# A change to a kernel

A Trainium2 kernel in raw Bass. Each change is traced through the code before it is run; then its result is given, and at the end why.

## The inputs

From the reference program:

~~~python
D_MODEL = 2048
BATCH = 1
SEQ = 512
DEPTH = 1
GRID_W = 64
CTX_LEN = 256
MLA_HEADS = 6
MLA_NOPE = 128
MLA_ROPE = 64
MLA_V = 128
MLA_Q_LORA = 512
MLA_KV_LORA = 256
ML_HEADS = 4
ML_DH = 192
ML_CHUNK = 64
ML_CONV = 3
NA_HEADS = 4
NA_DH = 128
NA_KR = 8
NA_KC = 16
D_FF = 256 * ((8 * D_MODEL // 3 + 255) // 256)
FFN_CONV = 3
ROPE_BASE = 10000.0
EPS = 1e-6
Q_BLOCK = 128
N_MOD = 6
MLA_W = MLA_HEADS * MLA_V
ML_W = ML_HEADS * ML_DH
NA_W = NA_HEADS * NA_DH
D_MIX = MLA_W + ML_W + NA_W
IN_SIZES = (MLA_Q_LORA, MLA_KV_LORA, MLA_ROPE, ML_W, ML_W, ML_W, ML_W, 2 * ML_HEADS, 2 * ML_HEADS, NA_W, NA_W, NA_W)
D_IN = sum(IN_SIZES)
IN_OFFSETS = tuple(sum(IN_SIZES[:i + 1]) for i in range(len(IN_SIZES) - 1))
kernel_name = 'hybrid_mla_mlstm_natten_convffn_dit'
_drawn_inputs = setup_inputs
def setup_inputs(seed: int = 0) -> dict:
    key = jax.random.key(seed)
    ks = jax.random.split(key, 25)
    f32 = jnp.float32
    L = DEPTH
    def nrm(i, shape, scale):
        return jax.random.normal(ks[i], shape, f32) * scale
    return {
        'x': nrm(0, (BATCH, SEQ, D_MODEL), 1.0),
        'c': nrm(1, (BATCH, D_MODEL), 1.0),
        'ctx': nrm(2, (BATCH, CTX_LEN, D_MODEL), 1.0),
        'c_ctx': nrm(3, (D_MODEL,), 1.0),
        'ada_w': nrm(4, (L, D_MODEL, N_MOD * D_MODEL), 0.5 * D_MODEL ** -0.5),
        'ada_b': nrm(5, (L, N_MOD * D_MODEL), 0.02),
        'norm1_g': 1.0 + nrm(6, (L, D_MODEL), 0.02),
        'norm2_g': 1.0 + nrm(7, (L, D_MODEL), 0.02),
        'w_in': nrm(8, (L, D_MODEL, D_IN), D_MODEL ** -0.5),
        'mla_q_norm': 1.0 + nrm(9, (L, MLA_Q_LORA), 0.02),
        'mla_kv_norm': 1.0 + nrm(10, (L, MLA_KV_LORA), 0.02),
        'mla_w_uq': nrm(11, (L, MLA_Q_LORA, MLA_HEADS * (MLA_NOPE + MLA_ROPE)), MLA_Q_LORA ** -0.5),
        'mla_w_uk': nrm(12, (L, MLA_KV_LORA, MLA_HEADS * MLA_NOPE), MLA_KV_LORA ** -0.5),
        'mla_w_uv': nrm(13, (L, MLA_KV_LORA, MLA_HEADS * MLA_V), MLA_KV_LORA ** -0.5),
        'ml_conv_w': nrm(14, (L, ML_CONV, 2 * ML_W), ML_CONV ** -0.5),
        'ml_conv_b': nrm(15, (L, 2 * ML_W), 0.02),
        'ml_i_bias': nrm(16, (L, 2, ML_HEADS), 0.1),
        'ml_f_bias': jnp.linspace(3.0, 6.0, ML_HEADS, dtype=f32) + nrm(17, (L, 2, ML_HEADS), 0.1),
        'na_rpb': nrm(18, (L, NA_HEADS, 2 * NA_KR - 1, 2 * NA_KC - 1), 0.1),
        'w_out': nrm(19, (L, D_MIX, D_MODEL), D_MIX ** -0.5),
        'ffn_w_up': nrm(20, (L, D_MODEL, 2 * D_FF), D_MODEL ** -0.5),
        'ffn_conv_w': nrm(21, (L, FFN_CONV, 2 * D_FF), FFN_CONV ** -0.5),
        'ffn_conv_b': nrm(22, (L, 2 * D_FF), 0.02),
        'ffn_w_down': nrm(23, (L, D_FF, D_MODEL), D_FF ** -0.5),
        'final_norm_g': 1.0 + nrm(24, (D_MODEL,), 0.02),
    }
def setup_inputs(seed=0):
    import zlib
    import numpy as np
    out = dict(_drawn_inputs(seed))
    spreads = {}
    factors = {'ctx': 3.367,
     'ada_b': 2.983,
     'norm1_g': 8.0,
     'norm2_g': 8.0,
     'mla_q_norm': 8.0,
     'mla_kv_norm': 8.0,
     'mla_w_uq': 3.843,
     'mla_w_uk': 4.146,
     'ml_conv_w': 2.955,
     'ml_conv_b': 64.0,
     'ml_i_bias': 28.896,
     'na_rpb': 8.0,
     'ffn_conv_b': 8.0,
     'final_norm_g': 8.212}
    for name, (base, spread) in spreads.items():
        noise = np.random.default_rng([zlib.crc32(name.encode()), seed]).standard_normal(out[name].shape)
        drawn = base * np.exp(spread * noise) if base else spread * noise
        out[name] = __import__('jax').numpy.asarray(drawn.astype(out[name].dtype))
    for name, factor in factors.items():
        out[name] = (out[name] * factor).astype(out[name].dtype)
    return out
~~~

## The kernel

This version passes the check below. Parts that the changes do not touch are left out, as marked.

~~~python
from contextlib import ExitStack
import concourse.bass as bass
from concourse import mybir
F32 = mybir.dt.float32
F32R = mybir.dt.float32r
ACT = mybir.ActivationFunctionType
ALU = mybir.AluOpType
AX_X = mybir.AxisListType.X
P = 128
DM, SEQ, CTX = 2048, 512, 256
TOK = SEQ + CTX
KT = DM // P
GRID_W = 64
ROWS = SEQ // GRID_W
MLA_H, NOPE, ROPE, MLA_V, Q_LORA, KV_LORA = 6, 128, 64, 128, 512, 256
ML_H, ML_D = 4, 192
ML_W = ML_H * ML_D
HALF = ML_D // 2
NA_H, NA_D, NA_KR, NA_KC = 4, 128, 8, 16
# ... lines 20 to 29 left out
QT = SEQ // P
KEYT = TOK // P
# ... lines 32 to 76 left out
    def at(self, name, shape, offset, dt=F32):
        per = 4
        for n in shape[1:]:
            per *= n
        assert offset + per <= self.size, (name, offset, per)
        return self.nc.alloc_sbuf_tensor_at(name, shape, dt, offset=self.base + offset)
# ... lines 83 to 88 left out
def build_program(nc, A, out):
    outer = ExitStack()
    with outer:
        def sb(name, shape, dt=F32, ctx=outer):
            return ctx.enter_context(nc.sbuf_tensor(name, shape, dt))
        def ps(name, shape, ctx):
            return ctx.enter_context(nc.psum_tensor(name, shape, F32))
        def sem(name):
            return outer.enter_context(nc.semaphore(name))
# ... lines 98 to 131 left out
def stage_front(nc, A, sb, ps, sem, pool_sem, proj, vtok, ones, eps, mod, bias_ada, g1col, g2col, gfcol, sc_ffn, lat):
    HB = KT // 2
    RING = 6
    NF = NFB + 1
    ORDER = (0, 2, 1, 3, 4)
    ends = []
    with ExitStack() as ctx:
# ... lines 139 to 143 left out
        ring = sb("i_ring", [P, RING, HB * 2 * P], F32, ctx)
# ... lines 145 to 147 left out
        st = [sb(f"i_stage{s}", [P, TOK], F32, ctx) for s in range(2)]
# ... lines 149 to 165 left out
        acc = [ring[:, g, :] for g in range(4)]
# ... lines 167 to 225 left out
        with nc.Block() as block:
# ... lines 227 to 232 left out
            def _(sp):
# ... lines 234 to 241 left out
                for b in range(2 * KT):
                    if b >= RING:
                        sp.wait_ge(ada_mm, b - RING + 1)
                    sp.dma_start(ring[:, b % RING, :], A["ada_first"][b, :, :]).then_inc(blk_ld[b % RING], 16)
# ... lines 246 to 291 left out
            def split_hi(act, u, s, i):
# ... lines 293 to 295 left out
                nc.scalar.activation(w_hi[s][:, :, :], raw[s][:, :, :], ACT.Copy).then_inc(hi_ok, 1)
# ... lines 297 to 320 left out
            def give(act, u):
                s, slot, w = u % 2, (u + NF) % 2, width_of(u)
                if u - 1 in VU:
# ... lines 324 to 327 left out
                    nc.scalar.activation(vs[:, :, :].rearrange("p k c -> p (k c)"),
                                         px[:, 2 * (n % 2):2 * (n % 2) + 2, :].rearrange("p a c -> p (a c)")[:, 0:TOK],
                                         ACT.Copy).then_inc(vt_ok, 1)
# ... lines 331 to 340 left out
            def first_out(act, e, n):
# ... lines 342 to 348 left out
                if n < 2:
                    nc.scalar.activation(t[:, :], pt[n][:, 0:TOK], ACT.Copy).then_inc(ev_ok, 1)
                elif n < NFB:
                    nc.scalar.activation(t[:, 0:SEQ], px[:, n - 2, :], ACT.Copy).then_inc(half_ok, 1)
                    nc.scalar.activation(t[:, SEQ:TOK], pt[n - 2][:, TOK:1024], ACT.Copy).then_inc(ev_ok, 1)
                    act.wait_ge(half_ok, n - 1)
                else:
                    nc.scalar.activation(t[:, 0:SEQ], px[:, 2, :], ACT.Copy).then_inc(ev_ok, 1)
                store(act, e, e % 2, (n if n < NFB else NB) * P, TOK if n < NFB else SEQ)
            @block.scalar
            def _(act):
# ... lines 360 to 375 left out
                for j in range(KT):
# ... lines 377 to 379 left out
                    nc.scalar.activation(st[j % 2][:, 0:2 * P], px[:, 3, 0:2 * P], ACT.Copy).then_inc(row_ok, 1)
# ... lines 381 to 383 left out
                    nc.scalar.activation(wf_hi[:, j % 3, :, :], wf[:, j % 3, :, :], ACT.Copy).then_inc(wfh, 1)
                    act.wait_ge(fl, 2 * (j + 1))
                    nc.scalar.activation(hn_hi[:, j, :], x32(j), ACT.Copy).then_inc(hh, 1)
# ... lines 387 to 390 left out
                def ada_copy(r):
# ... lines 392 to 394 left out
                    nc.scalar.activation(rows_sb.rearrange("p (a c) -> p a c", a=2), px[:, 0:2, :],
                                         ACT.Copy).then_inc(rows_ok, 1)
# ... lines 397 to 413 left out
            def split_lo(dve, u, s):
# ... lines 415 to 417 left out
                nc.vector.tensor_tensor(w_lo[s][:, :, :], raw[s][:, :, :], w_hi[s][:, :, :].bitcast(F32),
                                        ALU.subtract).then_inc(lo_ok, 1)
            def ada_step(dve, k, g):
# ... lines 421 to 425 left out
                if isinstance(k, int) and k == 0:
                    nc.vector.tensor_scalar(acc[g], ada[g % 2], col, None, ALU.mult).then_inc(ada_ok, 1)
                else:
                    nc.vector.scalar_tensor_tensor(acc[g], ada[g % 2], col, acc[g], ALU.mult, ALU.add).then_inc(ada_ok, 1)
            @block.vector
            def _(dve):
# ... lines 432 to 447 left out
                for j in range(KT):
# ... lines 449 to 465 left out
                    nc.vector.tensor_tensor(wf_lo[:, j % 3, :, :], wf[:, j % 3, :, :], wf_hi[:, j % 3, :, :].bitcast(F32),
                                            ALU.subtract).then_inc(wfl, 1)
# ... lines 468 to 471 left out
                    nc.vector.tensor_tensor(hn_lo[:, j, :], x32(j), hn_hi[:, j, :].bitcast(F32),
                                            ALU.subtract).then_inc(hl, 1)
# ... lines 474 to 578 left out
            def _(pe):
# ... lines 580 to 628 left out
                def ada_rows(r):
# ... lines 630 to 633 left out
                    for n in range(2):
                        for g in range(4):
                            a = r * 1024 + n * 512
                            mm = nc.tensor.matmul(px[32 * g:32 * g + 32, n, :], ones[:, 0:32], acc[g][:, a:a + 512],
                                                  start=True, stop=True, skip_group_check=True)
# ... lines 639 to 653 left out
                product(pe, KT + 2, 0, False)
                product(pe, KT + 2, 1, False)
    return ends
# ... lines 657 to 662 stand in the diff
LOADED = (MLA_H * MLA_V + ML_W) // P
LOW_EARLY = 6
SLOTS_R = 5
ORDER_R = (4, 5, 0, 1, 2, 3)
def stage_mix(nc, A, sb, ps, sem, proj, vtok, mix, ones, eps, front, spent, ends, lat, early):
    rrow = nc.dram_tensor("rrow", [2 * ML_H, KEYT, SEQ], F32, kind="Internal").ap()
    with ExitStack() as ctx:
        ident = sb("m_ident", [P, P], F32, ctx)
        ccol = sb("l_ccol", [P, KEYT + QT, 36], F32, ctx)
        rqs = sb("a_q_scale", [P, QT], F32, ctx)
        whole = sb("m_arena", [P, ARENA // 4], F32, ctx)
        arena = Arena(nc, nc.sbuf_base - ARENA, ARENA)
# ... lines 675 to 683 stand in the diff
                  ext=arena.at("n_slab_wide", [P, NA_ROWS, NA_EXT], 32768),
                  win=arena.at("n_window", [P, 3, NA_WC], 43520),
                  vw=arena.at("n_v_windows", [P, QT, 2, NA_W], NSM_AT + 28928),
                  vc=arena.at("n_v_context", [P, CTX // P, NA_W], NSM_AT + 45312))
        rows_st = sem("l_rows_stored")
        mla = stage_mla(nc, A, arena, ps, sem, proj, ones, eps, ident, rqs, rows_st, front, spent, ends, ml, lat)
        stage_heads(nc, A, arena, ps, sem, proj, vtok, mix, ident, ones, rqs, rows_st, mla, ml, na, early)
def stage_mla(nc, A, arena, ps, sem, proj, ones, eps, ident, rqs, rows_st, front, spent, ends, ml, lat):
    ccol, rrow = ml["ccol"], ml["rrow"]
# ... lines 693 to 700 left out
    q_s = arena.at("a_q_rope_stack", [P, MLA_H, SEQ], ML_AT + 24576, F32R)
    k_n = arena.at("a_k_nope", [P, MLA_H, TOK], 18432)
    k_rh = arena.at("a_k_rope_high", [P, TOK], 36864, F32R)
    k_rl = arena.at("a_k_rope_low", [P, TOK], ML_AT + 36864, F32R)
# ... lines 705 to 754 left out
    with ExitStack() as c2:
# ... lines 756 to 758 left out
        with nc.Block() as block:
# ... lines 760 to 799 left out
            def _(act):
# ... lines 801 to 804 left out
                def read(j):
                    kind, n = JOBS[j]
                    act.wait_ge(up, j + 1)
                    if kind == "qn":
                        nc.scalar.activation(q_n[:, n, :], pj[j % 2][:, 0:SEQ], ACT.Copy).then_inc(ev[j % 2], 1)
                    elif kind == "kn":
                        nc.scalar.activation(k_n[:, n, :], pj[j % 2][:, 0:TOK], ACT.Copy).then_inc(ev[j % 2], 1)
                    else:
                        half = MLA_H * MLA_V // 2
                        nc.scalar.activation(v[:, n, :].rearrange("p (a c) -> p a c", a=2),
                                             pj[j % 2][:, :].rearrange("p (a c) -> p a c", a=2)[:, :, 0:half],
                                             ACT.Copy).then_inc(ev[j % 2], 1)
                for j, (kind, n) in enumerate(JOBS):
# ... lines 818 to 832 left out
                    if (kind, n) == ("kn", 1):
                        act.wait_ge(rp, 2 * PAIR)
                        for m in range(2):
                            half = slice(ROPE * m, ROPE * m + ROPE)
                            nc.scalar.activation(q_s[half, m:MLA_H:2, :], q_r[half, :, :], ACT.Copy).then_inc(qh_ok, 1)
                    if (kind, n) == ("kn", 2):
                        act.wait_ge(rp, 2 * PAIR + 3)
                        nc.scalar.activation(k_rh[:, :], kr[0][:, :], ACT.Copy).then_inc(kh_ok, 1)
# ... lines 841 to 847 left out
            def _(dve):
# ... lines 849 to 900 left out
                for m in range(2):
                    half = slice(ROPE * m, ROPE * m + ROPE)
                    dve.wait_ge(qh_ok, m + 1)
                    nc.vector.tensor_tensor(q_rl[half, :, :], q_r[half, :, :], q_s[half, m:MLA_H:2, :].bitcast(F32),
                                            ALU.subtract).then_inc(ql_ok, 1)
                dve.wait_ge(kh_ok, 1)
                nc.vector.tensor_tensor(k_rl[:, :], kr[0][:, :], k_rh[:, :].bitcast(F32), ALU.subtract).then_inc(kl_ok, 1)
# ... lines 908 to 995 left out
def stage_heads(nc, A, arena, ps, sem, proj, vtok, mix, ident, ones, rqs, rows_st, mla, ml, na, early):
    with ExitStack() as ctx:
        banks = ps("m_banks", [P, 8, SEQ], ctx)
# ... lines 999 to 1010 left out
        ml_ld = sem("l_operands_loaded")
        og_ld = ml["og_ld"] = sem("l_output_gates_loaded")
# ... lines 1013 to 1017 left out
        one = softmax(nc, arena, SM_AT, sem, "a", MLA_H, mla_score, v, lambda t: rqs[:, t:t + 1], ident, 2,
                      [bank(0, 2), bank(2, 2)], bank(4, 2), [bank(6), bank(7)])
        two = mlstm(nc, arena, sem, ml, banks, ident)
        three = windows(nc, arena, NSM_AT, sem, na, ident, [bank(0), bank(1), bank(3)],
# ... lines 1022 to 1026 left out
        with nc.Block() as block:
            @block.sync
            def _(sp):
                sp.wait_ge(rows_st, 32)
                for dst, at, w in ((ml["q"], O_MQ, SEQ), (ml["k"], O_MK, TOK)):
                    r = row_of(at)
                    sp.dma_start(dst[:, :, :], proj[r:r + ML_W, 0:w].rearrange("(a p) t -> p a t", p=HALF)).then_inc(ml_ld, 16)
                for kt in range(KEYT):
                    sp.dma_start(ml["v"][:, kt, :, 0:ML_D], vtok[kt * P:(kt + 1) * P, 0:ML_W].rearrange("p (a c) -> p a c", c=ML_D)
                                 ).then_inc(ml_ld, 16)
                sp.dma_start(ml["causal"][:, :, :], A["causal"]).then_inc(two.c_ld, 16)
                for n in range(SLOTS_R):
                    two.load_rows(sp, n)
                sp.wait_ge(one.o_ok, MLA_H)
                sp.wait_ge(one.oe_ok, MLA_H)
                r = row_of(O_MO)
                sp.dma_start(ml["og"][:, :, :], proj[r:r + ML_W, 0:SEQ].rearrange("(a p) t -> p a t", p=HALF)).then_inc(og_ld, 16)
# ... lines 1044 to 1051 left out
                for n in range(SLOTS_R, two.UNITS):
                    two.load_rows(sp, n)
                    if n % KEYT == 4 and n // KEYT >= 2:
                        two.put(sp, n // KEYT - 2, mix)
                    if n >= SLOTS_R + 1:
                        for dst, src, s in parts[2 * (n - SLOTS_R - 1):2 * (n - SLOTS_R)]:
                            sp.dma_start(dst, src).then_inc(s, 16)
                sp.wait_ge(two.s_ok, two.UNITS)
                sp.wait_ge(two.hg_ok, 2 * (ML_H - 2))
# ... lines 1061 to 1066 left out
                two.put(sp, ML_H - 2, mix)
                sp.wait_ge(two.v_ok, two.UNITS)
                sp.wait_ge(one.stored[0], 16 * (MLA_H // 2))
                sp.wait_ge(one.stored[1], 16 * (MLA_H // 2))
# ... lines 1071 to 1073 left out
                two.put(sp, ML_H - 1, mix)
                sp.dma_start(w_raw[:, :, :], A["w_out"][0:1, :, :, :].rearrange("o p k m -> (o p) k m")).then_inc(early["w_ld"], 16)
                sp.wait_ge(two.stored, 16 * ML_H)
                sp.dma_start(x_raw[:, half:LOADED, :], rows[:, half:LOADED, :]).then_inc(mix_ld[1], 16)
            @block.tensor
            def _(pe):
                def to_mlstm(u):
                    if u == 0:
                        pe.wait_ge(ml_ld, 16 * (2 + KEYT))
                        pe.wait_ge(one.e_ok, one.UNITS)
                    two.score(pe, u)
                pe.wait_ge(qs_ld, 32)
                pe.wait_ge(kl_ok, 1)
                one.tensor(pe, to_mlstm)
                pe.wait_ge(one.oe_ok, MLA_H)
                two.tensor(pe)
                def after(u):
                    if u == 2:
                        two.turn(pe, ML_H - 1)
                def ready(u):
                    if u == 0:
                        pe.wait_ge(na_ld, 16 * 3)
                    if u == 2:
                        pe.wait_ge(two.hs_ok, QT * ML_H)
# ... lines 1098 to 1104 stand in the diff
                    two.finish(dve, u)
                    if u == 11:
                        dve.wait_ge(early["hi_ok"], 1)
                        nc.vector.tensor_tensor(w_lo[:, :, :], w_raw[:, :, :], w_hi[:, :, :].bitcast(F32),
                                                ALU.subtract).then_inc(early["lo_ok"], 1)
                    if u >= 12:
                        for k in range(2 * (u - 12), min(2 * (u - 12) + 2, LOW_EARLY)):
                            dve.wait_ge(early["mh_ok"], k + 1)
                            nc.vector.tensor_tensor(x_lo[:, k, :], x_raw[:, k, :], x_hi[:, k, :].bitcast(F32),
                                                    ALU.subtract).then_inc(early["ml_ok"], 1)
                def head_low(h):
                    nc.vector.tensor_tensor(by_block(x_lo[:, LOADED + h, :]), from_block(bank(2)),
                                            by_block(x_hi[:, LOADED + h, :].bitcast(F32)), ALU.subtract).then_inc(three.ol_ok, 1)
# ... lines 1118 to 1123 stand in the diff
                def slab():
                    pool.wait_ge(nb_ld, 16 * (ROWS + 1))
                    for a in range(NA_H):
# ... lines 1127 to 1130 left out
                two.gpsimd(pool, slab)
                three.gpsimd(pool)
            @block.scalar
            def _(act):
                def head_out(h):
                    if h >= 2:
                        act.wait_ge(one.stored[h % 2], 16 * (h // 2))
                    nc.scalar.activation(one.o[h % 2][:, :], bank(6 + h % 2), ACT.Copy).then_inc(one.oe_ok, 1)
                    act.wait_ge(one.oe_ok, h + 1)
# ... lines 1140 to 1146 stand in the diff
                def head_high(h):
                    if h == 0:
                        act.wait_ge(two.hg_ok, 2 * ML_H)
                    nc.scalar.activation(by_block(x_hi[:, LOADED + h, :]), from_block(bank(2)), ACT.Copy
                                         ).then_inc(three.oe_ok, 1)
                def after(u):
                    if u == 10:
                        act.wait_ge(early["w_ld"], 16)
                        nc.scalar.activation(w_hi[:, :, :], w_raw[:, :, :], ACT.Copy).then_inc(early["hi_ok"], 1)
                    if u >= 11:
                        for k in range(3 * (u - 11), min(3 * (u - 11) + 3, LOADED)):
# ... lines 1158 to 1161 left out
                            nc.scalar.activation(x_hi[:, k, :], x_raw[:, k, :], ACT.Copy).then_inc(early["mh_ok"], 1)
# ... lines 1163 to 1165 left out
def softmax(nc, arena, at, sem, tag, heads, score, v, scale, ident, lag, s_ps, t_ps, o_ps):
    D = P
    UNITS = heads * QT
# ... lines 1169 to 1174 left out
    mx, nm, rsum, rinv = (arena.at(f"{tag}_{n}", [P, UNITS], at + 96 * i) for i, n in enumerate(("max", "negmax", "sum", "inv")))
    at += 384
    f = Engines()
    f.UNITS = UNITS
# ... lines 1179 to 1191 left out
    def tensor(pe, drain):
# ... lines 1193 to 1204 left out
        for u in range(UNITS + lag):
            if u < UNITS:
# ... lines 1207 to 1209 left out
            else:
                drain(u - UNITS)
            if u >= lag:
# ... lines 1213 to 1217 left out
                for k in range(KEYT):
                    mm = nc.tensor.transpose(t_ps[:, k * P:(k + 1) * P], pn[w % lag][:, k * P:(k + 1) * P], ident[:, :])
                mm.then_inc(t_ok, 1)
# ... lines 1221 to 1227 stand in the diff
            if h >= 2:
                dve.wait_ge(o_ok, h - 1)
            nc.vector.tensor_copy(pT[h % 2][:, 4:KEYT, t * P:(t + 1) * P],
                                  t_ps[:, 4 * P:KEYT * P].rearrange("p (k q) -> p k q", q=P)).then_inc(tv_ok, 1)
        def inverse(u):
            dve.wait_ge(e_ok, u + 1)
            nc.vector.reciprocal(rinv[:, u:u + 1], rsum[:, u:u + 1]).then_inc(r_ok, 1)
        for u in range(UNITS + lag):
            if u < UNITS:
                dve.wait_ge(s_ok, u + 1)
                nc.vector.tensor_reduce(mx[:, u:u + 1], s_ps[u % 2][:, 0:TOK], AX_X, ALU.max).then_inc(mx_ok, 1)
                dve.wait_ge(mx_ok, u + 1)
                nc.vector.tensor_scalar(nm[:, u:u + 1], mx[:, u:u + 1], scale(u % QT), -1.0, ALU.mult,
                                        ALU.mult).then_inc(nm_ok, 1)
            if u >= lag:
# ... lines 1243 to 1255 stand in the diff
            if h >= 2:
                act.wait_ge(o_ok, h - 1)
            nc.scalar.activation(pT[h % 2][:, 0:4, t * P:(t + 1) * P],
                                 t_ps[:, 0:4 * P].rearrange("p (k q) -> p k q", q=P), ACT.Copy).then_inc(ta_ok, 1)
        def out(h):
            act.wait_ge(o_ok, h + 1)
            head_out(h)
        def turn_and_out(u):
            turned(u - lag)
            if (u - lag) % QT == 0 and u - lag >= 2 * QT:
                out((u - lag) // QT - 2)
        for u in range(UNITS + lag):
            if u < UNITS:
                act.wait_ge(nm_ok, u + 1)
                if u >= lag:
                    act.wait_ge(n_ok, u - lag + 1)
                nc.scalar.activation(pr[u % lag][:, :], s_ps[u % 2][:, 0:TOK], ACT.Exp, bias=nm[:, u:u + 1], scale=scale(u % QT),
                                     accum_out=rsum[:, u:u + 1]).then_inc(e_ok, 1)
            else:
# ... lines 1275 to 1280 stand in the diff
    return f
def windows(nc, arena, at, sem, na, ident, s_ps, t_ps, o_ps):
    D, LAG = P, 3
    UNITS = NA_H * QT
# ... lines 1285 to 1289 left out
    nm, rsum, rinv = (arena.at(f"c_{n}", [P, UNITS], at + 28672 + 64 * i) for i, n in enumerate(("negmax", "sum", "inv")))
# ... lines 1291 to 1304 left out
    def tensor(pe, after, ready, turnable, values_loaded):
        def score(u):
# ... lines 1307 to 1311 left out
            mine = q[:, h, b * P:(b + 1) * P]
            near = k[:, h, 0:SEQ].rearrange("p (r c) -> p r c", c=GRID_W)[:, :, NA_FROM[b]:NA_FROM[b] + NA_WC]
            nc.tensor.matmul(s[:, 0:NA_LOC].rearrange("p (r c) -> p r c", c=NA_WC), mine, near, start=True, stop=True)
            nc.tensor.matmul(s[:, NA_LOC:NA_KEYS], mine, k[:, h, SEQ:TOK], start=True, stop=True).then_inc(s_ok, 1)
# ... lines 1316 to 1324 left out
        def values(h):
# ... lines 1326 to 1329 left out
            o, p, at = o_ps, pT[h % 2], slice(h * D, (h + 1) * D)
            for n in range(LOC_T, KT_N):
                nc.tensor.matmul(o, vc[:, n - LOC_T, at], p[:, n, :], start=(n == LOC_T), stop=False, skip_group_check=True)
            for b in range(QT):
                mine = slice(b * P, (b + 1) * P)
                for n in range(LOC_T):
                    mm = nc.tensor.matmul(o[:, mine], vw[:, b, n, at], p[:, n, mine], start=False, stop=(n == LOC_T - 1),
                                          skip_group_check=True)
# ... lines 1338 to 1351 left out
    def vector(dve, after, head_low):
        def turned(w):
            h, b = w // QT, w % QT
            dve.wait_ge(t_ok, w + 1)
            if h >= 2:
                dve.wait_ge(o_ok, h - 1)
            nc.vector.tensor_copy(pT[h % 2][:, LOC_T:KT_N, b * P:(b + 1) * P],
                                  t_ps[w % 2][1][:, 0:LOC_T * P].rearrange("p (k q) -> p k q", q=P)).then_inc(tv_ok, 1)
        def low(h):
            dve.wait_ge(oe_ok, h + 1)
            head_low(h)
        for u in range(UNITS + LAG):
            if u < UNITS:
                s, kind = s_ps[u % len(s_ps)], NA_KIND[u % QT]
                dve.wait_ge(s_ok, u + 1)
                nc.vector.tensor_tensor(s[:, 0:NA_LOC], s[:, 0:NA_LOC], slab[:, u // QT, kind, :, :].rearrange("p r c -> p (r c)")[:, ::-1],
                                        ALU.add).then_inc(b_ok, 1)
                dve.wait_ge(b_ok, u + 1)
                nc.vector.tensor_reduce(nm[:, u:u + 1], s[:, 0:NA_KEYS], AX_X, ALU.max, negate=True).then_inc(nm_ok, 1)
                after(u)
            if 1 <= u <= UNITS:
                dve.wait_ge(e_ok, u)
                nc.vector.reciprocal(rinv[:, u - 1:u], rsum[:, u - 1:u]).then_inc(r_ok, 1)
            if u >= LAG:
                w = u - LAG
                turned(w)
                if w % QT == 1 and w > QT:
                    low(w // QT - 1)
        low(NA_H - 1)
    def gpsimd(pool):
        for u in range(UNITS):
# ... lines 1383 to 1386 left out
    def scalar(act, head_high, after):
        def turned(w):
            h, b = w // QT, w % QT
            act.wait_ge(t_ok, w + 1)
            if h >= 2:
                act.wait_ge(o_ok, h - 1)
            nc.scalar.activation(pT[h % 2][:, 0:LOC_T, b * P:(b + 1) * P],
                                 t_ps[w % 2][0][:, 0:LOC_T * P].rearrange("p (k q) -> p k q", q=P), ACT.Copy).then_inc(ta_ok, 1)
        def out(h):
            act.wait_ge(o_ok, h + 1)
            head_high(h)
        for u in range(UNITS + LAG):
            if u >= LAG:
                w = u - LAG
                turned(w)
                if w % QT == 1 and w > QT:
                    out(w // QT - 1)
            if u < UNITS:
                act.wait_ge(nm_ok, u + 1)
                if u >= LAG:
                    act.wait_ge(n_ok, u - LAG + 1)
                nc.scalar.activation(pr[u % LAG][:, :], s_ps[u % len(s_ps)][:, 0:NA_KEYS], ACT.Exp, bias=nm[:, u:u + 1], scale=1.0,
                                     accum_out=rsum[:, u:u + 1]).then_inc(e_ok, 1)
                after(u)
        out(NA_H - 1)
    f.tensor, f.vector, f.gpsimd, f.scalar = tensor, vector, gpsimd, scalar
    return f
def mlstm(nc, arena, sem, ml, banks, ident):
    ORDER = ORDER_R
    UNITS = ML_H * KEYT
    SLOTS = SLOTS_R
# ... lines 1418 to 1423 stand in the diff
    ho = [arena.at(f"g_head{n}", [HALF, 2, SEQ], WORK_AT + 10240 + 4096 * n) for n in range(2)]
    s_ps = [banks[:, n, :] for n in range(2)]
    b_ps = [banks[0:HALF, n, :] for n in (2, 7)]
# ... lines 1427 to 1433 stand in the diff
    def blocks(st, d):
        if st >= QT:
            return [(t, t + QT * (1 - d)) for t in range(QT)]
# ... lines 1437 to 1440 left out
    f.UNITS = UNITS
    s_ok = f.s_ok = sem("g_scored")
    v_ok = f.v_ok = sem("g_unit_done")
    c_ld = f.c_ld = sem("g_consts_loaded")
    r_ld = [sem(f"g_rows_loaded{n}") for n in range(SLOTS)]
    z_ok = sem("g_ones_set")
# ... lines 1447 to 1452 stand in the diff
    tu_ok = sem("g_head_turned")
    hg_ok = f.hg_ok = sem("g_head_gated")
    stored = f.stored = sem("g_stored")
    def load_rows(sp, n):
        h, st, s = n // KEYT, ORDER[n % KEYT], n % SLOTS
        if n >= SLOTS:
            sp.wait_ge(v_ok, n - SLOTS + 1)
        at = 0
        for d in (1, 0):
            w = SEQ if st >= QT else lat_widths(st)[1 - d]
            t0 = st * P if st < QT and d == 0 else 0
            src = bass.AP(rrow.tensor, ((ML_H * d + h) * KEYT + st) * SEQ + t0, [[0, P], [1, w]])
            sp.dma_start(ring[s][:, at:at + w], src).then_inc(r_ld[s], 16)
            at += w
    def put(sp, h, mix):
# ... lines 1468 to 1475 stand in the diff
            pool.wait_ge(r_ld[s], 32 * (n // SLOTS + 1))
            a = ring[s][:, st * P:(st + 2) * P]
            nc.gpsimd.tensor_tensor(a, a, causal[:, :, :].rearrange("p d c -> p (d c)"), ALU.add).then_inc(mk_ok, 1)
        for h in range(ML_H):
# ... lines 1480 to 1484 left out
    def weights(act, n):
        nonlocal masks
        h, st, s = n // KEYT, ORDER[n % KEYT], n % SLOTS
# ... lines 1488 to 1490 left out
        else:
            act.wait_ge(r_ld[s], 32 * (n // SLOTS + 1))
        at = 0
        for d in (1, 0):
            w = SEQ if st >= QT else lat_widths(st)[1 - d]
# ... lines 1496 to 1501 stand in the diff
            if h >= 1:
                act.wait_ge(hs_ok, QT * h)
            for t in range(QT):
                nc.scalar.activation(part[:, t, :], acc(1, t)[:, 0:ML_D], ACT.Copy, scale=den[:, 1, t:t + 1]).then_inc(pt_ok, 1)
        weights(act, AHEAD - 1)
# ... lines 1507 to 1514 stand in the diff
        if h >= 1:
            dve.wait_ge(pt_ok, QT * h)
        nc.vector.scalar_tensor_tensor(den[:, :, :], den_sums(), -1.0, floor, ALU.mult, ALU.max).then_inc(d_ok, 1)
# ... lines 1518 to 1521 left out
    def summed(dve, h):
# ... lines 1523 to 1525 left out
        for t in range(QT):
            dve.wait_ge(pt_ok, QT * h + t + 1)
            nc.vector.scalar_tensor_tensor(hs[h % 2][:, t, :], acc(0, t)[:, 0:ML_D], den[:, 0, t:t + 1], part[:, t, :], ALU.mult,
                                           ALU.add).then_inc(hs_ok, 1)
    def gated(dve, h):
        if h == 0:
            dve.wait_ge(ml["og_ld"], 16)
# ... lines 1533 to 1537 left out
    def vector(dve):
        def products(n):
            st, s = ORDER[n % KEYT], n % SLOTS
            dve.wait_ge(s_ok, n + 1)
            dve.wait_ge(w_ok, 2 * (n + 1))
            if st >= QT:
                both = ring[s][:, :].rearrange("p (d t) -> p d t", d=2)
                nc.vector.scalar_tensor_tensor(both, s_ps[n % 2].unsqueeze(1).to_broadcast([P, 2, SEQ]), ML_SCALE,
                                               both, ALU.mult, ALU.mult).then_inc(a_ok, 1)
                return
            w1, w0 = lat_widths(st)
# ... lines 1549 to 1557 stand in the diff
                    summed(dve, h)
                elif i == 2:
                    gated(dve, h)
        inverse(dve, ML_H - 1)
    def finish(dve, u):
        if u == 0:
            summed(dve, ML_H - 1)
        elif u == 3:
            gated(dve, ML_H - 1)
    def products_done(n):
        return 10 * (n // KEYT) + (1, 2, 4, 6, 8, 10)[n % KEYT]
    def score(pe, n):
        h, st = n // KEYT, ORDER[n % KEYT]
        if n >= 2:
            pe.wait_ge(a_ok, products_done(n - 2))
# ... lines 1573 to 1581 left out
            for t in range(QT):
                mm = nc.tensor.transpose(b_ps[a][:, t * P:(t + 1) * P], hs[h % 2][:, t, a * HALF:(a + 1) * HALF], ident[:, :])
            mm.then_inc(tu_ok, 1)
    def tensor(pe):
# ... lines 1586 to 1609 stand in the diff
    PLAIN = 4
    PAIRS = FT - PLAIN
    HK = KT // 2
    D0 = KT + 2 * PLAIN
    ud = nc.dram_tensor("u_spill", [FT, P, SEQ], F32, kind="Internal").ap()
    hd = nc.dram_tensor("h_spill", [P, KT, SEQ], F32, kind="Internal").ap()
    with ExitStack() as ctx:
# ... lines 1617 to 1631 left out
        t4 = [ground.at(f"f_t4_{n}", [P, w, SEQ // 2], at) for n, (w, at) in enumerate(((2, 11776), (2, 208512), (4, 138880)))]
# ... lines 1633 to 1638 left out
        u_hi, u_lo, u_raw = ([[ground.at(f"f_u_{n}{b}_{j}", [P, SEQ], at + skip, kind) for j, at in enumerate(u_at[b])] for b in range(2)]
# ... lines 1640 to 1652 left out
        acc = sem("f_sum_step")
# ... lines 1654 to 1700 left out
        FIRST_ORDER, ORDER = (0, 1, 2, 3, 4, 5, 6), (3, 0, 1, 2, 4, 5, 6)
# ... lines 1702 to 1740 left out
        with nc.Block() as block:
# ... lines 1742 to 1842 left out
            def split_hi(act, t, s, i, kt):
# ... lines 1844 to 1846 left out
                nc.scalar.activation(w_hi[s][:, 0:kt, :], raw[s][:, 0:kt, :], ACT.Copy).then_inc(hi_ok, 1)
            def square(act, t, n, m, s):
                act.wait_ge(ev_ok, t + 1)
                if positive(n - 1):
                    act.wait_ge(acc, n)
                nc.scalar.activation(sq[s], h[:, bass.ds(m, 1), :].rearrange("p a t -> p (a t)"),
                                     ACT.Square).then_inc(sq_ok, 1)
            def square_half(act, m, at, read, summed):
                act.wait_ge(*read)
                act.wait_ge(acc, summed)
# ... lines 1857 to 1861 left out
            def block_high(act, i, q, par, r):
# ... lines 1863 to 1872 left out
                nc.scalar.activation(slot_of(w_hi, q), source(par, q), ACT.Copy).then_inc(bh_ok, 1)
            def part_copy(act, i, q, par):
# ... lines 1875 to 1878 left out
                nc.scalar.activation(c[to][:, at], bank[par][frm][:, 0:HALF_T], ACT.Copy).then_inc(ra_ok, 1)
# ... lines 1880 to 1893 left out
            def u_high(act, g, j):
# ... lines 1895 to 1898 left out
                nc.scalar.activation(u_hi[g % 2][j][:, :], u_raw[g % 2][j][:, :], ACT.Copy).then_inc(uh_ok, 1)
            def form_high(act, q, k):
# ... lines 1901 to 1913 left out
                if shift is None:
                    nc.scalar.activation(to, frm, ACT.Copy).then_inc(th_ok, 1)
                else:
                    nc.scalar.activation(to, frm, ACT.Identity, bias=shift).then_inc(th_ok, 1)
            def high(act, n):
                k, at, f = item(n)
                act.wait_ge(xn, n + 1)
                nc.scalar.activation(x_hi[:, k, at], f, ACT.Identity, bias=mod[:, 3 * KT + k, 0:1]).then_inc(hh, 1)
# ... lines 1922 to 1929 left out
            def _(act):
# ... lines 1931 to 1939 left out
                for s in range(2):
                    act.wait_ge(w_ld[s], 16 * (KT // 2 + 1))
                    nc.scalar.activation(first_hi[s][:, :, :], raw[s][:, :, :], ACT.Copy).then_inc(hi_ok, 1)
# ... lines 1943 to 1960 left out
                nc.scalar.activation(w_hi[0][:, :, :], raw[0][:, :, :], ACT.Copy).then_inc(hi_ok, 1)
                act.wait_ge(mm_ok, F0)
                for n in range(KT, 2 * KT):
                    high(act, n)
                    if n == KT + HK:
                        act.wait_ge(w_ld[1], 16 * (KT // 2 + 2))
                        nc.scalar.activation(w_hi[1][:, :, :], raw[1][:, :, :], ACT.Copy).then_inc(hi_ok, 1)
# ... lines 1968 to 2013 left out
                def closing(i, par, r):
# ... lines 2015 to 2018 left out
                    else:
                        act.wait_ge(w_ld[0], 16 * (D0 // 2 + 1))
                        act.wait_ge(bl_ok, 7 * PAIRS)
                        nc.scalar.activation(down_hi[:, :, :], raw[0][:, 0:GT, :], ACT.Copy).then_inc(hi_ok, 1)
# ... lines 2023 to 2070 left out
            def split_lo(dve, t, s, kt):
# ... lines 2072 to 2074 left out
                nc.vector.tensor_tensor(w_lo[s][:, 0:kt, :], raw[s][:, 0:kt, :], w_hi[s][:, 0:kt, :].bitcast(F32),
                                        ALU.subtract).then_inc(lo_ok, 1)
            def split_lo_into(dve, t, to, frm, high):
                dve.wait_ge(hi_ok, t)
                nc.vector.tensor_tensor(to[:, :, :], frm[:, :, :], high[:, :, :].bitcast(F32), ALU.subtract).then_inc(lo_ok, 1)
# ... lines 2080 to 2107 left out
            def form_sum(dve, q, k):
                base, late, early, upper = h[:, k, LATE], h[:, HK + k, LATE], h[:, k, EARLY], h[:, HK + k, EARLY]
                if q == 1:
                    nc.vector.tensor_tensor(base, base, early, ALU.subtract).then_inc(ts_ok, 1)
                elif q == 2:
                    dve.wait_ge(ts_ok, HK)
                    nc.vector.tensor_tensor(late, late, base, ALU.subtract).then_inc(ts_ok, 1)
                elif q == 4:
                    dve.wait_ge(ts_ok, summed_by(2, k))
                    nc.vector.tensor_tensor(early, late, early, ALU.subtract).then_inc(ts_ok, 1)
                else:
                    dve.wait_ge(ts_ok, summed_by(2, k))
                    nc.vector.tensor_tensor(fourth(k), upper, late, ALU.subtract).then_inc(ts_ok, 1)
            def block_sum(dve, i, q, par, r):
                a11, a12, a21, a22 = (block_of(par, n) for n in range(4))
                s0, s1, s2 = (b[:, :, :] for b in S_buf)
                if q == 4:
# ... lines 2125 to 2127 left out
                    nc.vector.tensor_tensor(s2, a11, a21, ALU.subtract).then_inc(bs_ok, 1)
# ... lines 2129 to 2133 left out
                elif q == 2:
                    dve.wait_ge(bs_ok, sum_by(i, 1))
                    nc.vector.tensor_tensor(s1, s0, a11, ALU.subtract).then_inc(bs_ok, 1)
                else:
                    dve.wait_ge(bs_ok, sum_by(i, 2))
                    dve.wait_ge(bl_ok, split_by(i, 1))
                    nc.vector.tensor_tensor(s0, a12, s1, ALU.subtract).then_inc(bs_ok, 1)
            def block_low(dve, i, q, par):
                dve.wait_ge(bh_ok, split_by(i, q))
                nc.vector.tensor_tensor(slot_of(w_lo, q), source(par, q), slot_of(w_hi, q).bitcast(F32), ALU.subtract).then_inc(bl_ok, 1)
# ... lines 2144 to 2148 left out
            def form_low(dve, q, k):
                dve.wait_ge(th_ok, HK * {1: 0, 2: 1, 4: 2, 6: 3}[q] + k + 1)
                to, frm, high, shift = {
# ... lines 2152 to 2155 left out
                if shift is None:
                    nc.vector.tensor_tensor(to, frm, high.bitcast(F32), ALU.subtract).then_inc(tl_ok, 1)
                else:
                    nc.vector.scalar_tensor_tensor(to, frm, shift, high.bitcast(F32), ALU.add, ALU.subtract).then_inc(tl_ok, 1)
# ... lines 2160 to 2164 left out
            def add_square(dve, n, q, s):
                dve.wait_ge(sq_ok, q + 1)
                dve.wait_ge(acc, n + 1)
                nc.vector.tensor_tensor(ssum[:, :], ssum[:, :], sq[s], ALU.add).then_inc(acc, 1)
# ... lines 2169 to 2173 left out
            def add_square_half(dve, m, at, squared, summed):
                dve.wait_ge(sq_ok, squared)
                dve.wait_ge(acc, summed)
                nc.vector.tensor_tensor(ssum[:, at], ssum[:, at], sq[m % 2][:, at], ALU.add).then_inc(acc, 1)
# ... lines 2178 to 2182 left out
            def _(dve):
                for k in range(LOW_EARLY, LOADED):
                    dve.wait_ge(mh_ok, k + 1)
                    nc.vector.tensor_tensor(x_lo[:, k, :], x_raw[:, k, :], x_hi[:, k, :].bitcast(F32),
                                            ALU.subtract).then_inc(ml_ok, 1)
# ... lines 2188 to 2222 left out
                def low(n):
                    k, at, f = item(n)
                    dve.wait_ge(hh, n + 1)
                    nc.vector.scalar_tensor_tensor(x_lo[:, k, at], f, mod[:, 3 * KT + k, 0:1],
                                                   x_hi[:, k, at].bitcast(F32), ALU.add, ALU.subtract).then_inc(hl, 1)
# ... lines 2228 to 2365 left out
                def scaled(n):
                    k, at = item(n)[0:2]
                    nc.vector.scalar_tensor_tensor(h[:, k, at], h[:, k, at], gfcol[:, k:k + 1], rstd[:, at],
                                                   ALU.mult, ALU.mult).then_inc(fin, 1)
# ... lines 2370 to 2414 left out
            def half_products(pe, t, ks, v_hi, v_lo, sums):
                def one(s, at, to, done, mid=None):
# ... lines 2417 to 2429 left out
            def part(pe, i, q, par):
# ... lines 2431 to 2448 left out
                for k in range(HK):
                    high, low = form(q, k)
# ... lines 2451 to 2524 left out
    def at(col):
        if col is None:
            part = np.concatenate([w_in[0][:, O_KR:O_KR + ROPE], w_in[0][:, O_I:O_I + 4 * ML_H]], axis=1)
            return np.concatenate([part, np.zeros((DM, P - part.shape[1]), part.dtype)], axis=1)
        return w_in[0][:, col:col + P]
# ... lines 2530 to 2589 left out
~~~

## The check

Each version is built for the chip and then run in the instruction-level simulator with its race detector on. The run must end, and the outputs must be finite and agree with the reference within bounds. A version can fail by a data race, a semaphore race, a deadlock, NaN or inf, wrong values, a read of memory that it has not written, or a refusal by the build. The simulator fills memory that was never written with NaN and refuses most reads of bytes that still belong to an earlier tile.

## Change 1, to the kernel above

~~~diff
--- before.py
+++ after.py
@@ -657,6 +657,7 @@
 SM_AT = 58368
 ML_AT = 99840
 RING_AT = ML_AT + 81920
+ML_VW = ML_D + 2
 WORK_AT = 47360
 ARENA = 203776
 NSM_AT = 80128
@@ -675,9 +676,12 @@
         ml = dict(q=arena.at("l_q", [HALF, 2 * ML_H, SEQ], ML_AT + 40960),
                   k=arena.at("l_k", [HALF, 2 * ML_H, TOK], ML_AT),
                   og=arena.at("l_o", [HALF, 2 * ML_H, SEQ], ML_AT + 24576),
-                  v=arena.at("l_v", [P, KEYT, ML_H, ML_D + 1], ML_AT + 57344),
+                  v=arena.at("l_v", [P, KEYT, ML_H, ML_VW], ML_AT + 57344),
+                  v_lo=arena.at("l_v_low", [P, KEYT, ML_H, ML_VW], ML_AT + 57344, F32R),
+                  v_hi=[arena.at(f"l_v_high{h}", [P, KEYT, ML_VW], at, F32R) for h, at in enumerate((ML_AT + 76032, 65856, 70528, 75200))],
                   causal=arena.at("l_causal", [P, 2, P], RING_AT + 4096 * SLOTS_R),
                   ring=[arena.at(f"g_ring{n}", [P, 1024], RING_AT + 4096 * n) for n in range(SLOTS_R)],
+                  ring_lo=[arena.at(f"g_ring_low{n}", [P, 1024], RING_AT + 4096 * n, F32R) for n in range(SLOTS_R)],
                   ccol=ccol, rrow=rrow)
         na = dict(q=arena.at("n_q", [P, NA_H, SEQ], 0), k=arena.at("n_k", [P, NA_H, TOK], 8192),
                   slab=arena.at("n_slab", [P, NA_H, 3, ROWS, NA_WC], 20480),
@@ -1098,7 +1102,7 @@
                 three.tensor(pe, after, ready, lambda: pe.wait_ge(two.hg_ok, 2 * ML_H), lambda: pe.wait_ge(nv_ld, 16 * (4 * QT + 1)))
             @block.vector
             def _(dve):
-                one.vector(dve)
+                one.vector(dve, lambda: two.values_low(dve, 0))
                 two.vector(dve)
                 dve.wait_ge(bb, 3 * NA_H)
                 def after(u):
@@ -1118,6 +1122,7 @@
                 three.vector(dve, after, head_low)
             @block.gpsimd
             def _(pool):
+                two.set_ones(pool)
                 one.gpsimd(pool)
                 pool.wait_ge(one.o_ok, MLA_H)
                 pool.wait_ge(one.oe_ok, MLA_H)
@@ -1140,7 +1145,10 @@
                     act.dma_start(mix[h * P:(h + 1) * P, :], one.o[h % 2][:, :]).then_inc(one.stored[h % 2], 16)
                 def drain(u):
                     two.weights(act, u)
-                one.scalar(act, head_out, drain)
+                def values_high():
+                    act.wait_ge(ml_ld, 16 * (2 + KEYT))
+                    two.values_high(act, 0)
+                one.scalar(act, head_out, drain, values_high)
                 two.scalar(act)
                 for n in range(2):
                     act.wait_ge(one.stored[n], 16 * (MLA_H // 2))
@@ -1221,7 +1229,7 @@
                 if w >= QT:
                     values(w // QT - 1, SHARE[w % QT])
         values(heads - 1, tuple(range(KEYT)))
-    def vector(dve):
+    def vector(dve, aside):
         def turned(w):
             h, t = w // QT, w % QT
             dve.wait_ge(t_ok, w + 1)
@@ -1243,13 +1251,15 @@
                 turned(u - lag)
             if u < UNITS:
                 inverse(u)
+            if u == UNITS - 4:
+                aside()
     def gpsimd(pool):
         for u in range(UNITS):
             pool.wait_ge(r_ok, u + 1)
             if u >= lag:
                 pool.wait_ge(t_ok, u - lag + 1)
             nc.gpsimd.tensor_scalar(pn[u % lag][:, :], pr[u % lag][:, :], rinv[:, u:u + 1], None, ALU.mult).then_inc(n_ok, 1)
-    def scalar(act, head_out, drain):
+    def scalar(act, head_out, drain, aside):
         def turned(w):
             h, t = w // QT, w % QT
             act.wait_ge(t_ok, w + 1)
@@ -1275,6 +1285,8 @@
                 drain(u - UNITS)
             if u >= lag:
                 turn_and_out(u)
+            if u == UNITS - 5:
+                aside()
         out(heads - 2)
         out(heads - 1)
     f.tensor, f.vector, f.gpsimd, f.scalar = tensor, vector, gpsimd, scalar
@@ -1418,6 +1430,8 @@
     AHEAD = 3
     q, k, og, v = ml["q"], ml["k"], ml["og"], ml["v"]
     ring, causal, ccol, rrow = (ml[n] for n in ("ring", "causal", "ccol", "rrow"))
+    ring_lo, v_hi, v_lo = ml["ring_lo"], ml["v_hi"], ml["v_lo"]
+    ring_hi = [arena.at(f"g_ring_high{n}", [P, 1024], NSM_AT + 4096 * n, F32R) for n in range(2)]
     hs = [arena.at(f"g_sum{n}", [P, QT, ML_D], WORK_AT + 3072 * n) for n in range(2)]
     part = arena.at("g_part", [P, QT, ML_D], WORK_AT + 6144)
     den = arena.at("g_den", [P, 2, QT], WORK_AT + 9216)
@@ -1427,7 +1441,7 @@
     HALF_BANK = SEQ // 2
     def acc(d, t):
         at = HALF_BANK * (t % 2)
-        return banks[:, 3 + 2 * d + t // 2, at:at + ML_D + 1]
+        return banks[:, 3 + 2 * d + t // 2, at:at + ML_VW]
     def den_sums():
         return banks[:, 3:7, :].rearrange("p b (j c) -> p (b j) c", c=HALF_BANK)[:, :, ML_D:ML_D + 1].rearrange(
             "p (d t) c -> p d (t c)", d=2)
@@ -1447,6 +1461,10 @@
     mk_ok = sem("g_masked")
     w_ok = sem("g_weight_done")
     a_ok = sem("g_weighted_done")
+    ah_ok = sem("g_weighted_high")
+    al_ok = sem("g_weighted_low")
+    vh_ok = sem("g_values_high")
+    vl_ok = sem("g_values_low")
     d_ok = sem("g_den_step")
     pt_ok = sem("g_part_scaled")
     hs_ok = f.hs_ok = sem("g_head_summed")
@@ -1468,8 +1486,9 @@
         sp.wait_ge(hg_ok, 2 * (h + 1))
         r = MLA_H * MLA_V + h * ML_D
         sp.dma_start(mix[r:r + ML_D, :].rearrange("(a p) t -> p a t", p=HALF), ho[h % 2][:, :, :]).then_inc(stored, 16)
+    def set_ones(pool):
+        nc.gpsimd.memset(v[:, :, :, ML_D:ML_VW].rearrange("p k a c -> p (k a) c"), 1.0).then_inc(z_ok, 1)
     def gpsimd(pool, extra):
-        nc.gpsimd.memset(v[:, :, :, ML_D:ML_D + 1].rearrange("p k a c -> p (k a) c"), 1.0).then_inc(z_ok, 1)
         pool.wait_ge(c_ld, 16)
         def mask(n):
             st, s = ORDER[n % KEYT], n % SLOTS
@@ -1496,6 +1515,24 @@
             nc.scalar.activation(ring[s][:, at:at + w], ring[s][:, at:at + w], ACT.Exp,
                                  bias=ccol[:, st, 32 * d + h:32 * d + h + 1]).then_inc(w_ok, 1)
             at += w
+    def values_high(act, h):
+        act.wait_ge(z_ok, 1)
+        nc.scalar.activation(v_hi[h][:, :, :], v[:, :, h, :], ACT.Copy).then_inc(vh_ok, 1)
+    def values_low(dve, h):
+        dve.wait_ge(vh_ok, h + 1)
+        nc.vector.tensor_tensor(v_lo[:, :, h, :], v[:, :, h, :], v_hi[h][:, :, :].bitcast(F32), ALU.subtract).then_inc(vl_ok, 1)
+    def columns(n):
+        return 2 * SEQ if ORDER[n % KEYT] >= QT else SEQ + P
+    def high(act, n):
+        s, w = n % SLOTS, columns(n)
+        act.wait_ge(a_ok, products_done(n))
+        if n >= 2:
+            act.wait_ge(v_ok, n - 1)
+        nc.scalar.activation(ring_hi[n % 2][:, 0:w], ring[s][:, 0:w], ACT.Copy).then_inc(ah_ok, 1)
+    def low(dve, n):
+        s, w = n % SLOTS, columns(n)
+        dve.wait_ge(ah_ok, n + 1)
+        nc.vector.tensor_tensor(ring_lo[s][:, 0:w], ring[s][:, 0:w], ring_hi[n % 2][:, 0:w].bitcast(F32), ALU.subtract).then_inc(al_ok, 1)
     def scalar(act):
         def scaled(h):
             act.wait_ge(d_ok, 3 * (h + 1))
@@ -1507,8 +1544,12 @@
         for n in range(UNITS):
             if n + AHEAD < UNITS:
                 weights(act, n + AHEAD)
-            if n % KEYT == KEYT - 1:
-                scaled(n // KEYT)
+            high(act, n)
+            if n % KEYT == 2 and n // KEYT + 1 < ML_H:
+                values_high(act, n // KEYT + 1)
+            if n >= KEYT and n % KEYT == 0:
+                scaled(n // KEYT - 1)
+        scaled(ML_H - 1)
     def inverse(dve, h):
         floor = ccol[:, KEYT:KEYT + QT, h:h + 33:32].rearrange("p t d -> p d t")
         dve.wait_ge(v_ok, KEYT * (h + 1))
@@ -1549,9 +1590,14 @@
             for dst, frm in ((slice(0, w1), slice(0, w1)), (slice(w1, w1 + w0), slice(st * P, SEQ))):
                 nc.vector.scalar_tensor_tensor(ring[s][:, dst], s_ps[n % 2][:, frm], ML_SCALE, ring[s][:, dst], ALU.mult,
                                                ALU.mult).then_inc(a_ok, 1)
+        products(0)
         for n in range(UNITS):
-            products(n)
+            if n + 1 < UNITS:
+                products(n + 1)
+            low(dve, n)
             h, i = n // KEYT - 1, n % KEYT
+            if i == 3 and h + 2 < ML_H:
+                values_low(dve, h + 2)
             if h >= 0:
                 if i == 0:
                     inverse(dve, h)
@@ -1586,24 +1632,28 @@
         def values(n):
             h, i = n // KEYT, n % KEYT
             st, s = ORDER[i], n % SLOTS
-            pe.wait_ge(a_ok, products_done(n))
+            pe.wait_ge(al_ok, n + 1)
+            if i == 0:
+                pe.wait_ge(vl_ok, h + 1)
             for d in (1, 0):
                 for t, at in blocks(st, d):
                     if i == 0 and h >= 1 and t % 2 == 0:
                         pe.wait_ge(pt_ok if d else hs_ok, QT * (h - 1) + t + 2)
-                    mm = nc.tensor.matmul(acc(d, t), ring[s][:, at * P:(at + 1) * P], v[:, st, h, :], start=(i == 0 and t % 2 == 0),
-                                          stop=(i == KEYT - 1), skip_group_check=True)
+                    mine = slice(at * P, (at + 1) * P)
+                    for m, (w, x) in enumerate(((ring_hi[n % 2], v_hi[h][:, st, :]), (ring_hi[n % 2], v_lo[:, st, h, :]),
+                                                (ring_lo[s], v_hi[h][:, st, :]))):
+                        mm = nc.tensor.matmul(acc(d, t), w[:, mine], x, start=(i == 0 and t % 2 == 0 and m == 0),
+                                              stop=(i == KEYT - 1 and m == 2), skip_group_check=True)
             mm.then_inc(v_ok, 1)
         for n in range(UNITS):
             if n + 2 < UNITS:
                 score(pe, n + 2)
-            if n == 0:
-                pe.wait_ge(z_ok, 1)
             values(n)
             if n >= KEYT and n % KEYT == 1:
                 turn(pe, n // KEYT - 1)
     f.load_rows, f.put, f.weights, f.finish = load_rows, put, weights, finish
     f.score, f.turn = score, turn
+    f.values_high, f.values_low, f.set_ones = values_high, values_low, set_ones
     f.tensor, f.vector, f.gpsimd, f.scalar = tensor, vector, gpsimd, scalar
     return f
 def stage_tail(nc, A, out, ground, ps, sem, ones, eps, mod, sc_ffn, gfcol, early):
~~~

### Trace

1. Hunks in order.
 - `ML_VW` = 194 is added.
 - `l_v` widens to 194 columns. `l_v_low` aliases it as F32R. Four `l_v_high` tiles and five `g_ring_low` aliases of the ring are added.
 - `one.vector` and `one.scalar` gain an `aside`, fired at u = 20 (DVE) and u = 19 (ACT).
 - `set_ones` moves to the start of the Pool stream.
 - `ring_hi` takes two slots at NSM_AT.
 - `acc` widens to 194 columns.
 - Semaphores `ah_ok`, `al_ok`, `vh_ok` and `vl_ok` are added.
 - `scaled` moves one unit later, and `products` runs one unit ahead.
 - `values` issues three matmuls per block, and the PE wait on `z_ok` goes.

2. Space. `l_v` is 6·4·194·4 = 18624 bytes, from 157184 to 175808. `v_hi[0]` starts at 99840+76032 = 175872 and takes 4656, to 180528, under RING_AT = 181760. `v_hi[1]` is 65856–70512, `v_hi[2]` 70528–75184 and `v_hi[3]` 75200–79856, under NSM_AT = 80128. `ring_hi` is 80128–88320. `ho` ends at 47360+10240+8192 = 65792, below 65856. No printed mLSTM tile overlaps another, and ARENA is unchanged.

3. Do these bytes still belong to softmax? `v_hi[1..3]` and `ring_hi` lie between SM_AT and ML_AT, which softmax uses. Their first writes, `high(act, 0)` and `values_high(act, 1)`, are in `two.scalar`, after `out(heads - 1)` with `act.wait_ge(o_ok, h + 1)`. So PE has finished the last head, and the probabilities and their transposes are consumed. The output tiles `one.o` are still being stored by DMA, and their offset is in left-out lines. ACT waits for `one.stored` only after `two.scalar`. That wait fits `one.o` lying in windows' scratch, but the address cannot be settled from the printed lines.

4. Does `set_ones` run too early? It now has no wait. It writes columns 192–193 of each v row, while the `vtok` DMA writes `0:ML_D`: disjoint. The earlier stage's tiles printed at ML_AT end at 39936 above it, below v. SP waits for `rows_st` before loading q, k and v, so a row-store source inside v's bytes is conceivable; its offset is left out. This stays an unseen point, not a finding.

5. Who writes v before it is split? `values_high()` waits `ml_ld` 16·(2+6) = 128, exactly the two q/k loads plus six v loads. `z_ok` 1 covers the ones. `values_low(0)` waits `vh_ok` 1, then writes in place over v with identical access patterns. ACT's read of head 0 is complete by then. Head 1 occupies other columns. ACT at u = 19 needs nothing from DVE's u = 20, so no cycle arises there.

6. Later heads. ACT at n = 2, 8, 14 splits heads 1, 2, 3, making `vh_ok` 2, 3, 4. DVE at n = 3 has h = -1 and runs `values_low(1)`, waiting `vh_ok` 2; n = 9 runs head 2 and n = 15 head 3. At n = 21, h+2 = 4 is refused by the condition. PE waits `vl_ok` h+1 at n = 0, 6, 12, 18. Counts agree.

7. Ring data. `high(n)` waits `a_ok` at `products_done(n)`: 1, 2, 4, 6, 8, 10, then 11; these match one increment for a context unit and two for a latent one. Columns are 1024 or 640, and the two latent slices sum to (st+1)·128+(4−st)·128 if `lat_widths` is as its use implies. `low(n)` waits `ah_ok` n+1 and overwrites the ring slot. PE reads it after `al_ok` n+1. `load_rows(n+5)` waits `v_ok` n+1. `ring_hi[n % 2]` is rewritten only after `v_ok` ≥ n−1, meaning unit n−2 is done, which implies DVE's `low(n-2)` too. All reuse is ordered.

8. Is there a cycle at the head change? At n = 6 ACT runs `weights(9)` (rows need `v_ok` 5), `high(6)` (`a_ok` 11, `v_ok` 5), then `scaled(0)`. DVE at n = 6 runs `products(7)`, `low(6)`, then `inverse(0)`, which needs `v_ok` 6. PE's `values(6)` waits `al_ok` 7, then `pt_ok` 2 from `scaled(0)`, then `hs_ok` 2 from `summed(0)` on DVE at n = 7. Before that DVE needs `products(8)`, whose `score(8)` PE issued before `values(6)`. It also needs `low(7)`, whose `high(7)` asks `v_ok` 6, already met by unit 5. Nothing waits for unit 6 itself, so it moves.

9. Next, `gated(0)` at DVE n = 8 follows `products(9)` and `low(8)`. `score(9)` precedes `values(7)` on PE, and `high(8)` needs `v_ok` 7, which follows once `summed(0)` releases `values(6)`. The turn after `values(7)` needs `al_ok` 8, already given. ACT's `weights(10)` at n = 7 needs `v_ok` 6. Pool's masks and `extra` are placed in left-out lines, but `weights(9)` and `weights(8)` belong to one head. The first trip closes through `products(0)`, fed by `to_mlstm`; at the last, `scaled(3)` follows the loop and `inverse(3)` follows DVE's.

10. PSUM flags. At i = 0, t = 0, m = 0 `start` clears the bank's bits, as the Trainium skill's PSUM page says of a first matmul; m = 1, 2 add. t = 1 begins without start on clear bits and overwrites its own columns 256–449, then adds. Order t = 0..3 at st = 4 keeps even before odd. Width 194 fits the 256-column half. Bank reuse waits `pt_ok`/`hs_ok` for both halves (t+2), after `inverse` has read column 192.

11. Legality and values. Both matmul operands are F32R, written as F32R by ACT or DVE through the named tile or its alias. The moving width 194 is even. Omitting low·low costs about the product of two rounding errors, a small term. The extra ones column lands at 193, which `den_sums` never reads.

12. Windows' scratch overwrites `ring_hi` later. ACT arrives there after `scaled(3)`, which waits `d_ok` 12, and `inverse(3)` waits `v_ok` 24, so PE and DVE are finished. Semaphore waits follow ordered increments, each new one having a single incrementing engine.

13. Weighing: no printed line gives a fault. Remaining doubts are the unseen offsets of `one.o` and the row-store source, each a possible race. The riskiest new access is the in-place `ring_lo` write, closed by `dve.wait_ge(ah_ok, n + 1)` and `pe.wait_ge(al_ok, n + 1)`. The forecast is a pass.

Verdict before the run: it passes the check (chance of passing: 75 in 100).

### Result

The version passed the check. It also gave the right result on a Trainium2 chip.

## Why change 1 passed

A near version deadlocked:

~~~text
DeadlockException: Deadlock detected!
simulate(): machine quiescent with 10 timeline(s) still parked — deadlock:
  Core 0: PL waits for DVE, DVE waits for ACT, ACT waits for PL.
  The program has branches, so an instruction said to be still to come may never run.
  Core 0: PL is stuck at I-6311 (EventSemaphore, just before kernel.py:1260): a_inv_done (Sem215) is 20 and must be >= 21. DVE I-5829 (Reciprocal, kernel.py:1241) would add 1, but DVE is stuck at it; 3 more instructions would add to it.
[cut]
~~~

From that version to this one:

~~~diff
--- before.py
+++ after.py
@@ -1123,4 +1123,5 @@
             @block.gpsimd
             def _(pool):
+                two.set_ones(pool)
                 one.gpsimd(pool)
                 pool.wait_ge(one.o_ok, MLA_H)
@@ -1486,6 +1487,7 @@
         r = MLA_H * MLA_V + h * ML_D
         sp.dma_start(mix[r:r + ML_D, :].rearrange("(a p) t -> p a t", p=HALF), ho[h % 2][:, :, :]).then_inc(stored, 16)
+    def set_ones(pool):
+        nc.gpsimd.memset(v[:, :, :, ML_D:ML_VW].rearrange("p k a c -> p (k a) c"), 1.0).then_inc(z_ok, 1)
     def gpsimd(pool, extra):
-        nc.gpsimd.memset(v[:, :, :, ML_D:ML_VW].rearrange("p k a c -> p (k a) c"), 1.0).then_inc(z_ok, 1)
         pool.wait_ge(c_ld, 16)
         def mask(n):
@@ -1652,5 +1654,5 @@
     f.load_rows, f.put, f.weights, f.finish = load_rows, put, weights, finish
     f.score, f.turn = score, turn
-    f.values_high, f.values_low = values_high, values_low
+    f.values_high, f.values_low, f.set_ones = values_high, values_low, set_ones
     f.tensor, f.vector, f.gpsimd, f.scalar = tensor, vector, gpsimd, scalar
     return f
~~~

The weak place is the new early wait on `z_ok`. ACT calls `values_high()` after u = 19 of the softmax loop, and `values_high` does `act.wait_ge(z_ok, 1)`. The only increment of `z_ok` is the Pool memset. What keeps it right is `two.set_ones(pool)` placed before `one.gpsimd(pool)`: the memset has no wait before it, so ACT's wait depends on nothing that ACT must still do.

In the near version the memset stood at the top of `two`'s `gpsimd`, behind all 24 units of `one.gpsimd`. The message shows the ring. PL is stuck because `a_inv_done` is 20 and must be 21: that is `pool.wait_ge(r_ok, u + 1)` at u = 20. DVE is parked at the reciprocal of u = 20, whose `dve.wait_ge(e_ok, u + 1)` needs ACT's Exp of u = 20. ACT waits for PL, as the message says. The semaphore of that wait is in the cut part, but by the code it is `z_ok`: the other Pool count that ACT asks before its Exp of u = 20 is `n_ok` 19, and Pool has already passed its units 0 to 19. In-order issue on each engine closes the ring. The rule comes from the code and the message: a wait must not precede, on its engine, work that its increment's engine needs first.

The trace in hindsight. The forecast was right, but the trace did not examine the risk that mattered. Step 5 came nearest: "`z_ok` 1 covers the ones" notes the wait, and "ACT at u = 19 needs nothing from DVE's u = 20, so no cycle arises there" is true but tests only DVE. It never asks where Pool's memset stands in Pool's order. Step 4 saw the memset move, as a question of bytes only. Steps 3 and 4 rested on left-out offsets (`one.o`, the row-store source); the pass closes both doubts for the simulator's race detector only. Recounted, the byte sums, `ml_ld` 128, the `products_done` values and the `vh_ok` counts agree with the code. Step 8 is false in one place: it puts `summed(0)` on DVE at n = 7, behind `products(8)` and `low(7)`. The line `summed(dve, h)` stands directly under `inverse(dve, h)` in the `if i == 0:` branch, so it runs at n = 6. The chain is shorter than the trace says, and its conclusion that no cycle arises still holds. Step 3's "ACT waits for `one.stored` only after `two.scalar`" holds only for the last two stores, since `head_out` waits for the earlier ones.

To carry over. When a wait is moved into an earlier phase of an engine's stream, find the instruction that makes its increment and check that everything before it on its own queue can finish without the waiting engine's later work.
